# A change to a kernel

A Trainium2 kernel in raw Bass. Each change is traced through the code before it is run; then its result is given, and at the end why.

## The inputs

From the reference program:

~~~python
D_MODEL = 1024
BATCH = 1
SEQ = 512
DEPTH = 1
N_META = 16
BLOCK_Q = 128
EPS = 1e-6
NEG_INF = -1e30
SSM_WIDTH = D_MODEL // 2
SSM_GROUP = 16
SSM_GROUPS = SSM_WIDTH // SSM_GROUP
SSM_STATE = 64
DT_MIN = 1e-3
DT_MAX = 1e-1
ATT_HEADS = 4
QK_DIM = 64
V_DIM = 2 * QK_DIM
ATT_WIDTH = ATT_HEADS * V_DIM
QK_COLS = ATT_HEADS * 2 * QK_DIM
IN_COLS = SSM_WIDTH + 2 * QK_COLS + ATT_WIDTH + 2 * D_MODEL
SPLITS = (SSM_WIDTH,
          SSM_WIDTH + QK_COLS,
          SSM_WIDTH + 2 * QK_COLS,
          SSM_WIDTH + 2 * QK_COLS + ATT_WIDTH,
          SSM_WIDTH + 2 * QK_COLS + ATT_WIDTH + D_MODEL)
D_FF = ((8 * D_MODEL // 3 + 127) // 128) * 128
CONV_W = 3
DEPTH_2 = 2
GLA_HEADS = 4
GLA_DK = D_MODEL // 2 // GLA_HEADS
GLA_DV = D_MODEL // GLA_HEADS
GLA_GATE_RANK = 16
GLA_TAU = 16.0
GLA_CHUNK = 64
NSA_HEADS = 16
NSA_GROUPS = 4
NSA_HPG = NSA_HEADS // NSA_GROUPS
NSA_HEAD_DIM = D_MODEL // NSA_HEADS
CMP_BLOCK = 32
CMP_STRIDE = 16
CMP_HIDDEN = 256
SLC_BLOCK = 64
def setup_inputs(seed=0):
    out = dict(first_inputs(seed))
    for name, value in second_inputs(seed + 1).items():
        if name != "x":
            out[name + "_2"] = value
    return out
def setup_inputs(seed=0):
    import zlib
    import numpy as np
    out = dict(_drawn_inputs(seed))
    spreads = {}
    factors = {'ssm_a_re': 200.0,
     'ssm_glu_b': 8.0,
     'conv_b': 3.193,
     'gla_norm_g_2': 3.464,
     'nsa_cmp_pe_2': 3.792,
     'ssm_a_im': 10.739,
     'ssm_log_dt': 2.73,
     'ssm_b_re': 11.721,
     'ssm_b_im': 19.061,
     'ssm_c_re': 11.363,
     'ssm_c_im': 14.065}
    for name, (base, spread) in spreads.items():
        noise = np.random.default_rng([zlib.crc32(name.encode()), seed]).standard_normal(out[name].shape)
        drawn = base * np.exp(spread * noise) if base else spread * noise
        out[name] = __import__('jax').numpy.asarray(drawn.astype(out[name].dtype))
    for name, factor in factors.items():
        out[name] = (out[name] * factor).astype(out[name].dtype)
    return out
~~~

## The kernel

This version passes the check below. Parts that the changes do not touch are left out, as marked.

~~~python
from contextlib import ExitStack, contextmanager
import math
import numpy as np
import concourse.bass as bass
from concourse import mybir
F32 = mybir.dt.float32
I32 = mybir.dt.int32
U32 = mybir.dt.uint32
ALU = mybir.AluOpType
ACT = mybir.ActivationFunctionType
AX = mybir.AxisListType
P = 128
D = 1024
KD = D // P
SEQ = 512
META = 16
T1 = SEQ + META
HALF = T1 // 2
TT = SEQ // P
EPS = 1e-6
LN_EPS = 1e-5
# ... lines 22 to 29 left out
GH = 4
NH = 16
NG = 4
NCMP = 31
# ... lines 34 to 39 stand in the diff
    eye = np.eye(P, dtype=np.float32)
    c["ident"] = eye
    half = np.zeros((P, P), np.float32)
    half[:64, :64] = half[64:, 64:] = 1 / 64
    c["mean64"] = half
# ... lines 45 to 71 left out
    s["cos"], s["sin"] = rope(np.arange(SEQ))
    s["coscmp"], s["sincmp"] = rope(end)
    swap = np.zeros((P, P), np.float32)
    for b in (0, 64):
        for k in range(8):
# ... lines 77 to 86 stand in the diff
        for n in names:
            w = d[n].shape[1]
            out[n] = (at, at + w)
            at += w
# ... lines 91 to 98 left out
        ins.then_inc(self.sem, 1)
        self.eng.wait_ge(self.sem, self.n)
class Weights:
    def __init__(self, ring, landed, used):
# ... lines 103 to 108 stand in the diff
        self.total[n % RING] += 16 * len(parts)
        self.target.append(self.total[n % RING])
        return n
    def slot(self, n):
        return self.ring[:, n % RING, :]
    def retire(self, n, ins):
        ins.then_inc(self.used, 1)
        self.n_used += 1
        self.free[n] = (self.used, self.n_used)
    def retired_by(self, n, sem, value):
        self.free[n] = (sem, value)
# ... lines 120 to 129 stand in the diff
def slab_view(k, w):
    return lambda s: s[:, 0:k * w].rearrange("p (k w) -> p k w", k=k)
def tile_of(v, r=P):
    return v[0:r]
TILES1 = [(P, t, META + P * t) for t in range(TT)] + [(META, TT, 0)]
TILES2 = [(P, t, P * t) for t in range(TT)]
HALVES = ((0, HALF), (HALF, T1))
class Program:
    def __init__(self, nc, A, places1, places2, root):
        self.nc, self.A, self.p1, self.p2, self.root, self.stage_sems = nc, A, places1, places2, root, []
        self.ps = root.enter_context(nc.psum_tensor("ps", [P, 8, 512], F32))
# ... lines 141 to 150 stand in the diff
            yield ctx
    def recycle_semaphores(self):
        self.nc.clear_and_free_semaphores(self.stage_sems)
        self.stage_sems = []
        self.nc.all_engine_barrier()
    def sem(self, name):
        s = self.nc.alloc_semaphore(name=name)
        self.stage_sems.append(s)
        return s
    def sems(self, tag, *names):
        return [self.sem(f"{tag}_{x}") for x in names]
    def sb(self, ctx, name, shape, dt=F32):
        return ctx.enter_context(self.nc.sbuf_tensor(name, shape, dt))
    def const(self, which, name):
        a, b = (self.p1 if which == 1 else self.p2)[name]
        return self.A[f"const{which}"][:, a:b]
    def fm_slabs(self, w, c0, n, width=256):
        k = w.shape[0] // P
        return [self.W.add((slab_view(k, width), w[:, c0 + i * width:c0 + (i + 1) * width]
                            .rearrange("(k p) w -> p k w", p=P))) for i in range(n)]
    def tm_slabs(self, w, c0=0):
        return [self.W.add((slab_view(2, D), w[i * 256:(i + 1) * 256, c0:c0 + D]
                            .rearrange("(k p) w -> p k w", p=P))) for i in range(w.shape[0] // 256)]
    def cmp_slabs(self, w):
        return [self.W.add(*[(lambda s, h=h: s[64 * h:64 * h + 64, :].rearrange("p (k w) -> p k w", k=8),
# ... lines 176 to 191 stand in the diff
        self.n_glu = self.fm_slabs(A["ssm_glu_w"][0], 0, 1, 512)
        self.n_so, self.n_ao = [], []
        for i in range(2):
            self.n_so += self.fm_slabs(A["w_ssm_out"][0], i * 512, 1, 512)
            self.n_ao += self.fm_slabs(A["w_att_out"][0], i * 512, 1, 512)
# ... lines 197 to 208 left out
        self.n_moe = [self.moe_slabs(0)]
# ... lines 210 to 217 left out
    def fm_product(self, slab, kt, w, col, rhs, spans, done, m=P):
        v = slab_view(kt, w)(self.W.slot(slab))
        for bank, a, b in spans:
            for k in range(kt):
                ins = self.nc.tensor.matmul(self.ps[0:m, bank, 0:b - a], v[:, k, col:col + m], rhs(k, a, b),
                                            start=(k == 0), stop=(k == kt - 1))
        ins.then_inc(done, 1)
        return ins
    def tm_product(self, pe, slabs, lhsT, done, before=0, bank_free=None):
        n = 2 * len(slabs)
        for i, s in enumerate(slabs):
            self.W.arrived(pe, s)
            v = slab_view(2, D)(self.W.slot(s))
            for kk in range(2):
                k = 2 * i + kk
                for t in range(TT):
# ... lines 234 to 239 left out
                    if k == n - 1:
                        ins.then_inc(done, 1)
# ... lines 242 to 245 left out
    def norm_stage(self, tag, tiles, src, dst, dstT, kind, gam, bet, eps, loads=(), to_dram=None):
        nc, ps, W = self.nc, self.ps, self.W
        with self.new_stage() as ctx:
# ... lines 249 to 253 left out
            loaded, epsset, centred, rs, normed, turned, evac, dve_own, act_own = self.sems(
# ... lines 255 to 257 left out
            def _(act):
# ... lines 259 to 274 left out
                for i, (r, t, c0) in enumerate(tiles):
                    for hf in range(2):
                        act.wait_ge(turned, 2 * i + hf + 1)
                        v = ps[:, (2 * i + hf) % 8, :].rearrange("p (k c) -> p k c", k=4)[:, :, 0:r]
                        nc.scalar.copy(dstT[:, 4 * hf:4 * hf + 4, c0:c0 + r], v).then_inc(evac, 1)
# ... lines 280 to 324 left out
            def _(sp):
                W.send(sp)
                if to_dram is not None:
                    for i, (r, t, c0) in enumerate(tiles):
                        sp.wait_ge(normed, i + 1)
                        sp.dma_start(to_dram[t * P:(t + 1) * P, :], dst[:, t, :]).then_inc(self.out_stored, 16)
                    sp.wait_ge(self.out_stored, 16 * n)
    def s5_prepare(self, m, first_loads):
        nc, ps, W, A = self.nc, self.ps, self.W, self.A
        with self.new_stage() as ctx:
            ident = self.ident
# ... lines 336 to 343 left out
            loaded, par, padded, turned, sin_in, sin_out, own = self.sems(
# ... lines 345 to 362 left out
            def _(act):
                for to, frm in loads:
                    act.dma_start(to, frm).then_inc(loaded, 16)
                act.wait_ge(sin_in, 1)
                nc.scalar.activation(v["sn"], v["r"], ACT.Sin).then_inc(sin_out, 1)
                nc.scalar.activation(v["sh"], v["r"], ACT.Sin, scale=0.5).then_inc(sin_out, 1)
                for i in range(4):
                    act.wait_ge(turned, i + 1)
                    nc.scalar.copy(m["s5m"][:, i, :, :], ps[:, i, :].rearrange("p (t c) -> p t c", t=4))
            @block.vector
            def _(dve):
# ... lines 374 to 379 left out
                def reduce_by(x, parts):
                    src = x
                    for c in parts:
                        link(V.scalar_tensor_tensor(v["r"], v["kf"], -c, src, ALU.mult, ALU.add))
                        src = v["r"]
# ... lines 385 to 444 left out
            def _(pe):
                pe.wait_ge(loaded, 16 * (len(loads) + len(first_loads)))
                pe.wait_ge(padded, 1)
                for i in range(4):
                    for t in range(4):
                        src = bpad[:, i, 4 * t:4 * t + 4].rearrange("p j g c -> p (j g c)") if i < 2 else \
                            cpad[:, i - 2, t].rearrange("p g c -> p (g c)")
                        ins = nc.tensor.transpose(ps[:, i, t * P:(t + 1) * P], src, ident[:])
                    ins.then_inc(turned, 1)
            @block.sync
            def _(sp):
                for to, frm in first_loads:
                    sp.dma_start(to, frm).then_inc(loaded, 16)
                sp.wait_ge(loaded, 16 * (len(loads) + len(first_loads)))
                W.send(sp)
    def project_and_s5(self, m):
        nc, ps, W = self.nc, self.ps, self.W
# ... lines 462 to 565 left out
            def _(sp):
                W.send(sp)
    def qk_norm_stage(self, m):
        nc, ps, W, A = self.nc, self.ps, self.W, self.A
# ... lines 570 to 656 left out
            def _(sp):
                W.send(sp)
    def diff_attention(self, m):
        nc, ps, W = self.nc, self.ps, self.W
        units = [(hd, i) for hd in range(H1) for i in range(TT + 1)]
# ... lines 662 to 772 left out
            def _(sp):
                W.send(sp)
    def mix_stage(self, m):
        nc, ps, W, A = self.nc, self.ps, self.W, self.A
# ... lines 777 to 906 left out
            def _(sp):
                W.send(sp)
    def ffn_stage(self, hT, gT):
        nc, ps, W, A, h = self.nc, self.ps, self.W, self.A, self.h
# ... lines 911 to 985 left out
            def _(sp):
                W.send(sp)
    def first_block(self, stop=None):
        A, sb = self.A, self.sb
        with ExitStack() as ctx:
            m = {"hT": sb(ctx, "hT", [P, KD, T1]), "s5m": sb(ctx, "s5m", [P, 4, 4, P]),
                 "pw": sb(ctx, "pw", [P, 3, PAIRS, SC]), "dcol": sb(ctx, "dcol", [P, 4])}
            with ExitStack() as mid:
                m["qkvT"] = sb(mid, "qkvT", [P, 16, T1])
                m["gateT"] = sb(mid, "gateT", [P, 16, T1])
# ... lines 996 to 1021 left out
    def gla_project(self, m):
        nc, ps, W, A = self.nc, self.ps, self.W, self.A
        with self.new_stage() as ctx:
            sb = self.sb
            xT, qd, kn, kt = m["xT"], m["qd"], m["kn"], m["kt"]
# ... lines 1027 to 1031 left out
            X, mn, e = (sb(ctx, n, [P, GH, SEQ]) for n in ("gl_x", "gl_mn", "gl_e"))
# ... lines 1033 to 1093 left out
            def _(dve):
# ... lines 1095 to 1103 left out
                for hd in range(GH):
# ... lines 1105 to 1110 left out
                    V.tensor_tensor(mn[:, hd].rearrange("p (n t) -> p n t", t=64), c3,
                                    c3[:, :, 63:64].broadcast_to([P, 8, 64]), ALU.subtract).then_inc(dd_done, 1)
                dve.wait_ge(qk_out, 8)
                for hd in range(GH):
                    dve.wait_ge(eb_done, 2 * hd + 2)
                    V.tensor_copy(m["dec"][:, hd, :], e[:, hd].rearrange("p (n t) -> p n t", t=64)[:, :, 63]).then_inc(own, 1)
                    V.scalar_tensor_tensor(qd[:, hd], qd[:, hd], float(P) ** -0.5, e[:, hd], ALU.mult, ALU.mult).then_inc(own, 1)
# ... lines 1118 to 1123 left out
            def _(sp):
                W.send(sp)
    def gla_chunks(self, m):
        nc, ps, W = self.nc, self.ps, self.W
        with self.new_stage() as ctx:
# ... lines 1129 to 1134 left out
            loaded, zeroed, kt_done, kt_out, s_done, s_out, kv_done, st_done, o_done, o_out = self.sems(
                "gc", "loaded", "zeroed", "kt_done", "kt_out", "s_done", "s_out", "kv_done", "st_done", "o_done", "o_out")
            units = [(n, hd) for n in range(8) for hd in range(GH)]
            N = len(units)
            block = ctx.enter_context(nc.Block())
            def rows(n):
                return slice(64 * (n % 2), 64 * (n % 2) + 64)
            @block.tensor
            def _(pe):
# ... lines 1144 to 1148 left out
                for it in range(N + 2):
                    if it < N:
                        n, hd = units[it]
                        c = slice(64 * n, 64 * n + 64)
                        if it >= 2:
                            pe.wait_ge(s_out, it - 1)
# ... lines 1155 to 1162 left out
                    if u >= 0:
                        n, hd = units[u]
                        pe.wait_ge(s_out, u + 1)
# ... lines 1166 to 1176 left out
            def _(act):
                act.dma_start(mask[:], self.const(2, "glamask")).then_inc(loaded, 16)
                for t in range(TT):
                    act.wait_ge(kt_done, t + 1)
                    nc.scalar.copy(ktok[:, t, :], ps[:, t, :]).then_inc(kt_out, 1)
                for t in range(TT):
                    for hd in range(GH):
                        act.wait_ge(o_done, GH * (2 * t + 1) + hd + 1)
                        nc.scalar.copy(o[:, t, 256 * hd:256 * hd + 256], ps[:, 2 + hd, 0:256])\
                            .then_inc(o_out, 1)
            @block.vector
            def _(dve):
                V = nc.vector
                V.memset(S[:], 0.0).then_inc(zeroed, 1)
                dve.wait_ge(zeroed, 1)
                dve.wait_ge(loaded, 16)
                for it in range(N):
# ... lines 1194 to 1197 left out
                    V.copy_predicated(S[rows(n), it % 4, :], mask[rows(n), :].bitcast(U32), ps[rows(n), it % 2, 0:64])\
                        .then_inc(s_out, 1)
# ... lines 1200 to 1210 left out
            def _(sp):
                W.send(sp)
    def gla_out(self, m):
        nc, ps, W, A, h = self.nc, self.ps, self.W, self.A, self.h
        with self.new_stage() as ctx:
# ... lines 1216 to 1221 left out
            loaded, start, rs, o_ready, turned, t_out, y_done, y_out, own, actown = self.sems(
# ... lines 1223 to 1225 left out
            def _(pe):
                for t in range(TT):
                    pe.wait_ge(o_ready, t + 1)
                    for k in range(KD):
                        ins = nc.tensor.transpose(ps[:, 2 * t + k // 4, (k % 4) * P:(k % 4) * P + P], o[:, t, k * P:(k + 1) * P],
                                                  self.ident[:])
                    ins.then_inc(turned, 1)
                pe.wait_ge(t_out, TT)
                self.tm_product(pe, self.n_go, lambda k, t: oT[:, k, P * t:P * (t + 1)], y_done)
            @block.scalar
            def _(act):
                act.dma_start(gn[:], A["gla_norm_g_2"][0].partition_broadcast(P)).then_inc(loaded, 16)
# ... lines 1238 to 1245 left out
                for t in range(TT):
                    act.wait_ge(turned, t + 1)
                    nc.scalar.copy(oT[:, :, P * t:P * (t + 1)],
                                   ps[:, 2 * t:2 * t + 2, :].rearrange("p b (k c) -> p (b k) c", k=4)).then_inc(t_out, 1)
            @block.vector
            def _(dve):
                link = Chain(dve, own)
                V = nc.vector
                V.memset(eps[:], LN_EPS).then_inc(start, 1)
# ... lines 1255 to 1261 left out
                for t in range(TT):
                    dve.wait_ge(y_done, t + 1)
                    x = h[:, t, :].rearrange("p (a c) -> p a c", a=2)
                    V.scalar_tensor_tensor(x, x, ALPHA, ps[:, 2 * t:2 * t + 2, :], ALU.mult, ALU.add).then_inc(y_out, 1)
# ... lines 1266 to 1272 stand in the diff
            wr = sb(ctx, tag + "_wr", [P, KD, NE])
# ... lines 1274 to 1291 stand in the diff
                pe.wait_ge(loaded, 16 * len(loads))
                for t in range(TT):
                    for k in range(KD):
# ... lines 1295 to 1343 stand in the diff
                V = nc.vector
                def rank(dst, x, n, below):
                    link(V.memset(beats[:, :, 0:n, :], 0.0))
                    for c in range(4):
                        for a, b, op in ((0, c, ALU.is_gt), (c + 1, 4, ALU.is_ge)):
                            if a < b:
                                link(V.tensor_tensor(beats[:, c, 0:n, a:b], x[:, :, c:c + 1].broadcast_to([P, n, b - a]),
                                                     x[:, :, a:b], op))
                    for c in range(1, 4):
# ... lines 1353 to 1359 stand in the diff
                rank(by4(sel), by4(biased), 16, 2.0)
# ... lines 1361 to 1404 stand in the diff
                m = {"xT": xT, "qd": sb(gl, "qd", [P, GH, SEQ]), "kn": sb(gl, "kn", [P, GH, SEQ]),
                     "kt": sb(gl, "kt", [P, GH, SEQ]), "v": sb(gl, "gv", [P, TT, D]), "r": sb(gl, "gr", [P, TT, D]),
                     "dec": sb(gl, "dec", [P, GH, 8])}
                self.gla_project(m)
                m["o"] = sb(gl, "go", [P, TT, D])
                self.gla_chunks(m)
# ... lines 1411 to 1421 stand in the diff
            self.norm_stage("l1", TILES2, h, h, xT, "ln", g, b, LN_EPS, loads=ln_loads(0, 1))
            self.nsa(xT)
            if stop == "nsa":
# ... lines 1425 to 1431 stand in the diff
        with ExitStack() as ctx:
            m = {"xT": xT, "qT": sb(ctx, "nqT", [P, KD, SEQ]), "kd": sb(ctx, "nkd", [P, 2, NG, SEQ]),
                 "vsw": sb(ctx, "nvsw", [P, TT, 512]), "gates": sb(ctx, "ngates", [P, TT, 48]),
# ... lines 1435 to 1441 left out
    def nsa_project(self, m):
        nc, ps, W, A = self.nc, self.ps, self.W, self.A
        with self.new_stage() as ctx:
            sb = self.sb
            xT, kd = m["xT"], m["kd"]
            raw = sb(ctx, "np_raw", [P, 2, SEQ])
            t2 = sb(ctx, "np_t2", [P, 2, SEQ])
# ... lines 1449 to 1452 left out
            loaded, pr_done, raw_out, sw_done, rope_done, kc_out, v_done, v_out, g_done, g_out, dup, own, cosd = self.sems(
# ... lines 1454 to 1466 left out
            def _(pe):
# ... lines 1468 to 1510 left out
                ins.then_inc(g_done, 1)
                W.retired_by(self.n_gate, g_done, 1)
            @block.scalar
            def _(act):
                for to, frm in loads:
                    act.dma_start(to, frm).then_inc(loaded, 16)
                for it, (kind, n, i, what) in enumerate(tiles):
                    if kind == "rope":
# ... lines 1519 to 1523 left out
                        nc.scalar.copy(raw[:, r % 2], ps[:, it % 4, :]).then_inc(raw_out, 1)
                for t in range(TT):
                    act.wait_ge(v_done, t + 1)
                    nc.scalar.copy(m["vsw"][:, t, :], ps[:, (6 + t) % 8, :]).then_inc(v_out, 1)
                act.wait_ge(g_done, 1)
# ... lines 1529 to 1531 left out
            def _(dve):
# ... lines 1533 to 1536 left out
                for it, (kind, n, i, what) in enumerate(tiles):
                    if kind == "flat":
                        dve.wait_ge(pr_done, it + 1)
                        src = ps[:, it % 4, :].rearrange("p (n t) -> p n t", t=16)
# ... lines 1541 to 1554 left out
                    V.scalar_tensor_tensor(t2[:, 0], raw[:, s], scale, cos[:], ALU.mult, ALU.mult).then_inc(cosd, 1)
# ... lines 1556 to 1558 left out
                    if what[0] == "q":
                        V.tensor_tensor(m["qT"][:, what[1], :], t2[:, 0], t2[:, 1], ALU.add).then_inc(rope_done, 1)
# ... lines 1561 to 1573 left out
            def _(sp):
                W.send(sp)
                for j in range(2):
                    for i in range(2):
                        sp.wait_ge(rope_done, 8 + 2 * j + i + 1)
                        for g in range(2):
                            a, b = slice(64 * g, 64 * g + 64), slice(64 - 64 * g, 128 - 64 * g)
                            sp.dma_start(kd[b, j, 2 * i + g, :], kd[a, j, 2 * i + g, :]).then_inc(dup, 16)
                sp.wait_ge(dup, 16 * 8)
    def nsa_compress(self, m):
        nc, ps, W, A = self.nc, self.ps, self.W, self.A
        with self.new_stage() as ctx:
# ... lines 1586 to 1591 left out
            t1 = sb(ctx, "cm_t1", [P, 2 * C2])
            cs = sb(ctx, "cm_cs", [P, 2 * NCMP])
            swap = sb(ctx, "cm_swap", [P, P])
            loaded, h_done, h_out, k_done, k_out, sw_done, v_done, v_out, own = self.sems(
# ... lines 1596 to 1604 left out
            def _(pe):
                for kv in range(2):
                    for q in range(4):
# ... lines 1608 to 1610 left out
                        for p8 in range(8):
                            pos = 8 * q + p8
                            half, p16 = divmod(pos, 16)
# ... lines 1614 to 1640 left out
            def _(act):
                for to, frm in loads:
                    act.dma_start(to, frm).then_inc(loaded, 16)
                for kv in range(2):
                    act.wait_ge(h_done, kv + 1)
                    nc.scalar.activation(h1[:, kv].rearrange("p k a c -> p (k a) c"), ps[:, 4 * kv:4 * kv + 4, 0:C2], ACT.Silu)\
                        .then_inc(h_out, 1)
                act.wait_ge(k_done, 1)
                nc.scalar.copy(raw[:], ps[:, 0, 0:2 * C2]).then_inc(k_out, 1)
                act.wait_ge(v_done, 1)
                nc.scalar.copy(m["vc"][:].rearrange("p g d -> p (g d)"), ps[0:NCMP, 1, 0:256]).then_inc(v_out, 1)
            @block.vector
            def _(dve):
# ... lines 1654 to 1657 left out
                def by4(x):
                    return x.rearrange("p (g n) -> p g n", g=4)
# ... lines 1660 to 1667 left out
            def _(sp):
                W.send(sp)
    def nsa_attention(self, m):
        nc, ps, W = self.nc, self.ps, self.W
        with self.new_stage() as ctx:
# ... lines 1673 to 1681 left out
            loaded, s_done, c_read, maxed, exped, w_done, t_done, t_out, o_done, o_out, own = self.sems(
# ... lines 1683 to 1685 left out
            units = [(hd, i) for hd in range(NH) for i in range(TT)]
# ... lines 1687 to 1790 left out
            def _(sp):
                W.send(sp)
    def nsa_out(self, m):
        nc, ps, W, h = self.nc, self.ps, self.W, self.h
# ... lines 1795 to 1798 left out
            def _(pe):
                self.tm_product(pe, self.n_no, lambda k, t: m["xT"][:, k, P * t:P * (t + 1)], y_done)
            @block.vector
            def _(dve):
                for t in range(TT):
                    dve.wait_ge(y_done, t + 1)
                    x = h[:, t, :].rearrange("p (a c) -> p a c", a=2)
                    nc.vector.scalar_tensor_tensor(x, x, ALPHA, ps[:, 2 * t:2 * t + 2, :], ALU.mult, ALU.add).then_inc(y_out, 1)
            @block.sync
            def _(sp):
                W.send(sp)
def build(nc, A, out, places1, places2, stop=None):
# ... lines 1811 to 1819 left out
                def _(sp):
                    for n in range(K.W.sent - RING, K.W.sent):
                        K.W.arrived(sp, n)
# ... lines 1823 to 1830 left out
    arrays, A = {}, {}
# ... lines 1832 to 1836 left out
        A[name] = nc.dram_tensor(f"in_{name}", a.shape, _mybir.dt.from_np(a.dtype), kind="ExternalInput").ap()
# ... lines 1838 to 1841 left out
~~~

## The check

Each version is built for the chip and then run in the instruction-level simulator with its race detector on. The run must end, and the outputs must be finite and agree with the reference within bounds. A version can fail by a data race, a semaphore race, a deadlock, NaN or inf, wrong values, a read of memory that it has not written, or a refusal by the build. The simulator fills memory that was never written with NaN and refuses most reads of bytes that still belong to an earlier tile.

## Change 1, to the kernel above

~~~diff
--- before.py
+++ after.py
@@ -34,6 +34,9 @@
 NE = 16
 ALPHA = 4 ** 0.25
 EG = 4
+NGRP = NE // EG
+NB = SEQ // P + NGRP - 1
+XROW = D + EG
 RING = 6
 def constants():
     c = {}
@@ -77,10 +80,8 @@
             swap[b + k + 8, b + k] = 1
             swap[b + k, b + 8 + k] = 1
     s["swap"] = swap
-    pick = np.zeros((P, NE, P), np.float32)
-    for e in range(NE):
-        pick[e, e] = 1
-    s["pick"] = pick.reshape(P, -1)
+    s["before"] = (np.arange(P)[:, None] < np.arange(P)[None]).astype(np.float32)
+    s["block"] = np.broadcast_to(np.arange(NB, dtype=np.float32), (P, NB))
     c2 = np.concatenate(list(s.values()), 1)
     def places(d, names):
         at, out = 0, {}
@@ -103,6 +104,7 @@
         self.ring, self.landed, self.used = ring, landed, used
         self.parts, self.target, self.total = [], [], [0] * RING
         self.sent, self.n_used, self.free = 0, 0, {}
+        self.held = None
     def add(self, *parts):
         n = len(self.parts)
         self.parts.append(parts)
@@ -120,10 +122,12 @@
     def send(self, sp):
         while self.sent < len(self.parts) and (self.sent < RING or self.sent - RING in self.free):
             n = self.sent
+            if n == self.held:
+                break
             if n >= RING:
                 sp.wait_ge(*self.free[n - RING])
             for view, src in self.parts[n]:
-                sp.dma_start(view(self.slot(n)), src).then_inc(self.landed[n % RING], 16)
+                sp.dma_start(view(self.slot(n)), src() if callable(src) else src).then_inc(self.landed[n % RING], 16)
             self.sent += 1
     def arrived(self, pe, n):
         pe.wait_ge(self.landed[n % RING], self.target[n])
@@ -141,10 +145,14 @@
         self.ring = self.sb(root, "ring", [P, RING, 2048])
         self.ident = self.sb(root, "ident", [P, P])
         self.h = self.sb(root, "h", [P, TT + 1, D])
+        self.x_slots = nc.dram_tensor("x_slots", (NB * P, XROW), F32).ap()
+        self.y_slots = nc.dram_tensor("y_slots", (NB * P, D), F32).ap()
         self.W = Weights(self.ring, self.sems("slab_landed", *range(RING)), self.sem("slab_used"))
         self.out_stored = self.sem("out_stored")
         self.stage_sems = []
+        self.group = [None] * NB
         self.weight_order()
+        self.W.held = self.n_moe[0][0][0]
     @contextmanager
     def new_stage(self):
         with ExitStack() as ctx:
@@ -176,16 +184,22 @@
                               w[i * 512:(i + 1) * 512, :].rearrange("(k p) w -> p k w", p=64)) for h in range(2)])
                 for i in range(4)]
     def moe_slabs(self, l):
-        groups = []
-        for g in range(NE // EG):
-            gu, dn = [], []
-            for e in range(g * EG, g * EG + EG):
-                gu.append((self.fm_slabs(self.A["moe_w_gate_2"][l, e], 0, 1)[0],
-                           self.fm_slabs(self.A["moe_w_up_2"][l, e], 0, 1)[0]))
-            for e in range(g * EG, g * EG + EG):
-                dn += self.tm_slabs(self.A["moe_w_down_2"][l, e])
-            groups.append((gu, dn))
-        return groups
+        units = []
+        for blk in range(NB):
+            for e in range(EG):
+                def expert(name, blk=blk, e=e):
+                    return self.A[name][l][bass.ds(self.group[blk] * EG + e, 1)]
+                slabs = []
+                for half in range(2):
+                    slabs.append(self.W.add(*[
+                        (lambda s, j=j: s.rearrange("p (k w) -> p k w", k=4)[:, :, 256 * j:256 * j + 256],
+                         lambda name=name, half=half, expert=expert: expert(name)[:, 512 * half:512 * half + 512, :]
+                         .rearrange("o (k p) w -> p (o k) w", p=P))
+                        for j, name in enumerate(("moe_w_gate_2", "moe_w_up_2"))]))
+                slabs.append(self.W.add((slab_view(2, D), lambda expert=expert: expert("moe_w_down_2")
+                                         .rearrange("o (k p) w -> p (o k) w", p=P))))
+                units.append(slabs)
+        return units
     def weight_order(self):
         A = self.A
         self.n_in = self.fm_slabs(A["w_in"][0], 0, 16)
@@ -1266,7 +1280,7 @@
             @block.sync
             def _(sp):
                 W.send(sp)
-    def moe_stage(self, tag, groups, xT, pick):
+    def moe_stage(self, tag, units, next_held, xT, first):
         nc, ps, W, A, h = self.nc, self.ps, self.W, self.A, self.h
         with self.new_stage() as ctx:
             sb = self.sb
@@ -1274,18 +1288,33 @@
             br = sb(ctx, tag + "_br", [P, NE])
             s, biased, sel, w, gate = (sb(ctx, f"{tag}_{n}", [P, TT * NE]) for n in ("s", "biased", "sel", "w", "gate"))
             beats = sb(ctx, tag + "_beats", [P, 4, 16, 4])
-            gs = sb(ctx, tag + "_gs", [P, 16])
-            gsel = sb(ctx, tag + "_gsel", [P, 16])
+            gs, gsel, place = (sb(ctx, f"{tag}_{n}", [P, 16]) for n in ("gs", "gsel", "place"))
             ws = sb(ctx, tag + "_ws", [P, 2, TT])
-            gateT = sb(ctx, tag + "_gateT", [NE, SEQ])
-            sg, t1 = (sb(ctx, f"{tag}_{n}", [P, 2, SEQ]) for n in ("sg", "t1"))
-            hT = sb(ctx, tag + "_hT", [P, 2 * EG, SEQ])
-            loaded, lg_done, s_out, gate_done, gt_done, gt_out, gu_done, b_done, sg_out, h_done, y_done, y_out, own = self.sems(
-                tag, "loaded", "lg_done", "s_out", "gate_done", "gt_done", "gt_out", "gu_done", "b_done", "sg_out",
-                "h_done", "y_done", "y_out", "own")
+            before, ones = sb(ctx, tag + "_before", [P, P]), sb(ctx, tag + "_ones", [P, P])
+            count, nblk, first_blk = (sb(ctx, f"{tag}_{n}", [P, NGRP]) for n in ("count", "nblk", "first_blk"))
+            blockno, gidf = sb(ctx, tag + "_blockno", [P, NB]), sb(ctx, tag + "_gidf", [P, NB])
+            gid = sb(ctx, tag + "_gid", [P, NB], I32)
+            slotf = sb(ctx, tag + "_slotf", [P, TT])
+            slot = sb(ctx, tag + "_slot", [P, TT], U32)
+            rows = sb(ctx, tag + "_rows", [P, TT, XROW])
+            xb = sb(ctx, tag + "_xb", [P, 2, XROW])
+            gw = sb(ctx, tag + "_gw", [P, 2, EG])
+            xbT = sb(ctx, tag + "_xbT", [P, 2, KD, P])
+            sg = sb(ctx, tag + "_sg", [P, 2, 256])
+            hb = sb(ctx, tag + "_hb", [P, 2, 256])
+            hT = sb(ctx, tag + "_hT", [P, 2, 2, P])
+            yb = sb(ctx, tag + "_yb", [P, 2, D])
+            yg = sb(ctx, tag + "_yg", [P, TT, D])
+            (loaded, zeroed, ones_set, rows_in, lg_done, s_out, g_done, cum_done, gid_done, slot_done, sent, xt_done, xt_out,
+             gu_done, sg_out, h_done, t_done, t_out, d_done, y_out, y_in, h_out, own) = self.sems(
+                tag, "loaded", "zeroed", "ones_set", "rows_in", "lg_done", "s_out", "g_done", "cum_done", "gid_done", "slot_done",
+                "sent", "xt_done", "xt_out", "gu_done", "sg_out", "h_done", "t_done", "t_out", "d_done",
+                "y_out", "y_in", "h_out", "own")
+            x_in, y_stored = self.sems(tag + "_x_in", 0, 1), self.sems(tag + "_y_stored", 0, 1)
             loads = [(wr[:], A["moe_w_router_2"].rearrange("(k p) e -> p k e", p=P)),
-                     (br[:], A["moe_b_router_2"].partition_broadcast(P))]
-            NGR = len(groups)
+                     (br[:], A["moe_b_router_2"].partition_broadcast(P)),
+                     (before[:], self.const(2, "before")), (blockno[:], self.const(2, "block"))]
+            NU = len(units)
             block = ctx.enter_context(nc.Block())
             @block.tensor
             def _(pe):
@@ -1295,49 +1324,135 @@
                         ins = nc.tensor.matmul(ps[:, 0, NE * t:NE * (t + 1)], xT[:, k, P * t:P * (t + 1)], wr[:, k, :],
                                                start=(k == 0), stop=(k == KD - 1))
                 ins.then_inc(lg_done, 1)
-                pe.wait_ge(gate_done, 1)
-                for t in range(TT):
-                    ins = nc.tensor.transpose(ps[0:NE, 7, P * t:P * (t + 1)], gate[:, NE * t:NE * (t + 1)], self.ident[:])
-                ins.then_inc(gt_done, 1)
-                for g, (gu, dn) in enumerate(groups):
-                    for e, slabs in enumerate(gu):
-                        ee = g * EG + e
-                        for i in range(2):
-                            y = 2 * ee + i
-                            if e == 0 and g:
-                                pe.wait_ge(y_out, TT * (g - 1) + i + 1)
-                            if y >= 2:
-                                pe.wait_ge(h_done, y - 1)
-                            else:
-                                pe.wait_ge(s_out, 1)
-                            b = 2 * (y % 2)
-                            for j, n in enumerate(slabs):
-                                W.arrived(pe, n)
-                                self.fm_product(n, KD, 256, i * P, lambda k, a, c: xT[:, k, a:c], [(b + j, 0, SEQ)], gu_done)
-                                if i == 1:
-                                    W.retired_by(n, gu_done, 2 * y + j + 1)
-                            if i == 0:
-                                if e == 0 and g:
-                                    pe.wait_ge(y_out, TT * (g - 1) + 3)
-                                if ee == 0:
-                                    pe.wait_ge(gt_out, 1)
-                                nc.tensor.matmul(ps[:, 4 + ee % 2, :], pick[:, ee, :], gateT[:], start=True, stop=True)\
-                                    .then_inc(b_done, 1)
-                    pe.wait_ge(h_done, 2 * EG * (g + 1))
-                    if g:
-                        pe.wait_ge(y_out, TT * g)
-                    self.tm_product(pe, dn, lambda k, t: hT[:, k, P * t:P * (t + 1)], y_done, before=TT * g)
+                pe.wait_ge(g_done, 1)
+                pe.wait_ge(ones_set, 1)
+                for t in range(TT):
+                    nc.tensor.matmul(ps[:, 1, 4 * t:4 * t + 4], before[:], gsel[:, 4 * t:4 * t + 4], start=True, stop=(t == 0))
+                    for t2 in range(t):
+                        nc.tensor.matmul(ps[:, 1, 4 * t:4 * t + 4], ones[:], gsel[:, 4 * t2:4 * t2 + 4], start=False,
+                                         stop=(t2 == t - 1))
+                for t in range(TT):
+                    ins = nc.tensor.matmul(ps[:, 1, 16:20], ones[:], gsel[:, 4 * t:4 * t + 4], start=(t == 0), stop=(t == TT - 1))
+                ins.then_inc(cum_done, 1)
+                def turn_x(blk, q):
+                    if q == 0:
+                        pe.wait_ge(x_in[blk % 2], 16 * (blk // 2 + 1))
+                    if 2 * blk + q:
+                        pe.wait_ge(xt_out, 2 * blk + q)
+                    for k in range(4):
+                        ins = nc.tensor.transpose(ps[:, 7, P * k:P * (k + 1)], xb[:, blk % 2, P * (4 * q + k):P * (4 * q + k + 1)],
+                                                  self.ident[:])
+                    ins.then_inc(xt_done, 1)
+                turn_x(0, 0)
+                turn_x(0, 1)
+                for it in range(NU + 2):
+                    if it < NU:
+                        blk, e = divmod(it, EG)
+                        if e == 0:
+                            pe.wait_ge(xt_out, 2 * blk + 2)
+                        if it >= 2:
+                            pe.wait_ge(h_done, it - 1)
+                        elif it == 1:
+                            pe.wait_ge(slot_done, 1)
+                        for half in range(2):
+                            n = units[it][half]
+                            W.arrived(pe, n)
+                            v = slab_view(4, 512)(W.slot(n))
+                            for k in range(4):
+                                ins = nc.tensor.matmul(ps[:, it % 2, :], xbT[:, blk % 2, 4 * half + k, :], v[:, k, :],
+                                                       start=(half == 0 and k == 0), stop=(half == 1 and k == 3))
+                            if half == 0:
+                                W.retire(n, ins)
+                        ins.then_inc(gu_done, 1)
+                        W.retired_by(n, gu_done, it + 1)
+                        if e in (1, 2) and blk + 1 < NB:
+                            turn_x(blk + 1, e - 1)
+                    u = it - 1
+                    if 0 <= u < NU:
+                        pe.wait_ge(h_done, u + 1)
+                        if u:
+                            pe.wait_ge(t_out, u)
+                        for k in range(2):
+                            ins = nc.tensor.transpose(ps[:, 2, P * k:P * (k + 1)], hb[:, u % 2, P * k:P * (k + 1)], self.ident[:])
+                        ins.then_inc(t_done, 1)
+                    u = it - 2
+                    if u >= 0:
+                        blk, e = divmod(u, EG)
+                        n = units[u][2]
+                        W.arrived(pe, n)
+                        pe.wait_ge(t_out, u + 1)
+                        if e == 0 and blk >= 2:
+                            pe.wait_ge(y_out, blk - 1)
+                        v = slab_view(2, D)(W.slot(n))
+                        for k in range(2):
+                            for hf in range(2):
+                                ins = nc.tensor.matmul(ps[:, 3 + 2 * (blk % 2) + hf, :], hT[:, u % 2, k, :],
+                                                       v[:, k, 512 * hf:512 * hf + 512], start=(e == 0 and k == 0),
+                                                       stop=(e == EG - 1 and k == 1))
+                        ins.then_inc(d_done, 1)
+                        W.retired_by(n, d_done, u + 1)
             @block.scalar
             def _(act):
                 for to, frm in loads:
                     act.dma_start(to, frm).then_inc(loaded, 16)
+                for t in range(TT):
+                    nc.scalar.copy(rows[:, t, 0:D], h[:, t, :]).then_inc(rows_in, 1)
                 act.wait_ge(lg_done, 1)
                 nc.scalar.activation(s[:], ps[:, 0, 0:TT * NE], ACT.Sigmoid).then_inc(s_out, 1)
-                for y in range(2 * NE):
-                    act.wait_ge(gu_done, 2 * y + 1)
-                    if y >= 2:
-                        act.wait_ge(h_done, y - 1)
-                    nc.scalar.activation(sg[:, y % 2], ps[:, 2 * (y % 2), :], ACT.Silu).then_inc(sg_out, 1)
+                def load_x(blk):
+                    if blk >= 2:
+                        act.wait_ge(xt_done, 2 * (blk - 1))
+                        act.wait_ge(h_done, EG * (blk - 1))
+                    act.dma_start(xb[:, blk % 2, :], self.x_slots[P * blk:P * (blk + 1), :]).then_inc(x_in[blk % 2], 16)
+                def copy_x(blk, q):
+                    act.wait_ge(xt_done, 2 * blk + q + 1)
+                    nc.scalar.copy(xbT[:, blk % 2, 4 * q:4 * q + 4, :].rearrange("p k c -> p (k c)"), ps[:, 7, :])\
+                        .then_inc(xt_out, 1)
+                act.wait_ge(sent, 16 * (TT + (NB if first else 0)))
+                load_x(0)
+                load_x(1)
+                copy_x(0, 0)
+                copy_x(0, 1)
+                for it in range(NU + 1):
+                    if it < NU:
+                        blk, e = divmod(it, EG)
+                        act.wait_ge(gu_done, it + 1)
+                        if it >= 2:
+                            act.wait_ge(h_done, it - 1)
+                        nc.scalar.activation(sg[:, it % 2], ps[:, it % 2, 0:256], ACT.Silu).then_inc(sg_out, 1)
+                        if e in (1, 2) and blk + 1 < NB:
+                            copy_x(blk + 1, e - 1)
+                    u = it - 1
+                    if u >= 0:
+                        act.wait_ge(t_done, u + 1)
+                        if u >= 2:
+                            act.wait_ge(d_done, u - 1)
+                        nc.scalar.copy(hT[:, u % 2].rearrange("p k c -> p (k c)"), ps[:, 2, 0:256]).then_inc(t_out, 1)
+                        if u % EG == EG - 1 and u // EG + 2 < NB:
+                            load_x(u // EG + 2)
+            @block.gpsimd
+            def _(pool):
+                if first:
+                    nc.gpsimd.memset(yg[:, 0:2, :], 0.0).then_inc(zeroed, 1)
+                    pool.wait_ge(zeroed, 1)
+                    z = yg[:, 0:2, :].rearrange("p a c -> p (a c)")[:, 0:XROW]
+                    for blk in range(NB):
+                        pool.dma_start(self.x_slots[P * blk:P * (blk + 1), :], z).then_inc(sent, 16)
+                base = 16 * NB if first else 0
+                if first:
+                    pool.wait_ge(sent, base)
+                pool.wait_ge(slot_done, 1)
+                for t in range(TT):
+                    nc.gpsimd.indirect_dma_start(self.x_slots, bass.IndirectOffsetOnAxis(slot[:, t:t + 1], 0),
+                                                 rows[:, t, :], None).then_inc(sent, 16)
+                for blk in range(NB):
+                    pool.wait_ge(y_out, blk + 1)
+                    pool.dma_start(self.y_slots[P * blk:P * (blk + 1), :], yb[:, blk % 2, :]).then_inc(y_stored[blk % 2], 16)
+                for i in range(2):
+                    pool.wait_ge(y_stored[i], 16 * ((NB + 1 - i) // 2))
+                for t in range(TT):
+                    nc.gpsimd.indirect_dma_start(yg[:, t, :], None, self.y_slots,
+                                                 bass.IndirectOffsetOnAxis(slot[:, t:t + 1], 0)).then_inc(y_in, 16)
             @block.vector
             def _(dve):
                 link = Chain(dve, own)
@@ -1353,7 +1468,8 @@
                         link(V.tensor_tensor(beats[:, 0, 0:n, :], beats[:, 0, 0:n, :], beats[:, c, 0:n, :], ALU.add))
                     link(V.tensor_scalar(dst, beats[:, 0, 0:n, :], below, None, ALU.is_lt))
                 def by4(x, n=16):
-                    return x[:].rearrange("p (a b) -> p a b", a=n)
+                    return x[:, :].rearrange("p (a b) -> p a b", a=n)
+                V.memset(ones[:], 1.0).then_inc(ones_set, 1)
                 dve.wait_ge(loaded, 16 * len(loads))
                 dve.wait_ge(s_out, 1)
                 link(V.tensor_tensor(by4(biased, TT), by4(s, TT), br[:].unsqueeze(1).broadcast_to([P, TT, NE]), ALU.add))
@@ -1361,44 +1477,71 @@
                 link(V.tensor_tensor(w[:], sel[:], biased[:], ALU.mult))
                 link(V.reduce_sum(gs[:], by4(w), AX.X))
                 rank(by4(gsel, 4), by4(gs, 4), 4, 1.0)
+                link(V.tensor_copy(place[:], gsel[:]))
+                link(V.tensor_copy(gs[:], gsel[:]))
+                V.tensor_copy(count[:, 0:1], gsel[:, 0:1]).then_inc(g_done, 1)
+                dve.wait_ge(g_done, 1)
                 link(V.tensor_tensor(w[:], sel[:], s[:], ALU.mult))
-                link(V.tensor_tensor(by4(w), by4(w), gsel[:].unsqueeze(2).broadcast_to([P, 16, 4]), ALU.mult))
+                link(V.tensor_tensor(by4(w), by4(w), gs[:].unsqueeze(2).broadcast_to([P, 16, 4]), ALU.mult))
                 link(V.reduce_sum(ws[:, 0], by4(w, TT), AX.X))
                 link(V.reciprocal(ws[:, 1], ws[:, 0]))
-                V.tensor_tensor(by4(gate, TT), by4(w, TT), ws[:, 1].unsqueeze(2).broadcast_to([P, TT, NE]), ALU.mult)\
-                    .then_inc(gate_done, 1)
-                dve.wait_ge(gt_done, 1)
-                V.tensor_copy(gateT[:], ps[0:NE, 7, :]).then_inc(gt_out, 1)
-                for y in range(2 * NE):
-                    g, u = divmod(y, 2 * EG)
-                    dve.wait_ge(sg_out, y + 1)
-                    dve.wait_ge(gu_done, 2 * y + 2)
-                    dve.wait_ge(b_done, y // 2 + 1)
-                    if y:
-                        dve.wait_ge(h_done, y)
-                    link(V.tensor_tensor(t1[:, y % 2], sg[:, y % 2], ps[:, 2 * (y % 2) + 1, :], ALU.mult))
-                    V.tensor_tensor(hT[:, u, :], t1[:, y % 2], ps[:, 4 + (y // 2) % 2, :], ALU.mult).then_inc(h_done, 1)
-                    if u == 2 * EG - 1:
-                        for t in range(TT):
-                            dve.wait_ge(y_done, TT * g + t + 1)
-                            if g:
-                                dve.wait_ge(y_out, TT * (g - 1) + t + 1)
-                            x = h[:, t, :].rearrange("p (a c) -> p a c", a=2)
-                            V.scalar_tensor_tensor(x, x, ALPHA if g == 0 else 1.0, ps[:, 2 * t:2 * t + 2, :],
-                                                   ALU.mult, ALU.add).then_inc(y_out, 1)
+                link(V.tensor_tensor(by4(gate, TT), by4(w, TT), ws[:, 1].unsqueeze(2).broadcast_to([P, TT, NE]), ALU.mult))
+                link(V.reduce_sum(rows[:, :, D:XROW], gate[:].rearrange("p (t g e) -> p t e g", t=TT, g=NGRP), AX.X))
+                dve.wait_ge(cum_done, 1)
+                link(V.tensor_copy(count[:], ps[:, 1, 16:20]))
+                link(V.tensor_scalar(nblk[:], count[:], 0.0, None, ALU.is_gt))
+                for k in range(1, SEQ // P):
+                    link(V.scalar_tensor_tensor(nblk[:], count[:], float(P * k), nblk[:], ALU.is_gt, ALU.add))
+                link(V.memset(first_blk[:], 0.0))
+                for g in range(1, NGRP):
+                    link(V.tensor_tensor(first_blk[:, g:g + 1], first_blk[:, g - 1:g], nblk[:, g - 1:g], ALU.add))
+                link(V.tensor_scalar(gidf[:], blockno[:], first_blk[:, 1:2], None, ALU.is_ge))
+                for g in range(2, NGRP):
+                    link(V.scalar_tensor_tensor(gidf[:], blockno[:], first_blk[:, g:g + 1], gidf[:], ALU.is_ge, ALU.add))
+                V.tensor_copy(gid[:], gidf[:]).then_inc(gid_done, 1)
+                link(V.tensor_scalar(first_blk[:], first_blk[:], float(P), None, ALU.mult))
+                link(V.tensor_tensor(by4(gs, TT), by4(ps[:, 1, 0:16], TT), first_blk[:].unsqueeze(1).broadcast_to([P, TT, NGRP]),
+                                     ALU.add))
+                link(V.tensor_tensor(gs[:], gs[:], place[:], ALU.mult))
+                link(V.reduce_sum(slotf[:], by4(gs, TT), AX.X))
+                dve.wait_ge(rows_in, TT)
+                V.tensor_copy(slot[:], slotf[:]).then_inc(slot_done, 1)
+                for it in range(NU):
+                    blk, e = divmod(it, EG)
+                    dve.wait_ge(sg_out, it + 1)
+                    if e == 0:
+                        dve.wait_ge(x_in[blk % 2], 16 * (blk // 2 + 1))
+                        link(V.tensor_copy(gw[:, blk % 2, :], xb[:, blk % 2, D:XROW]))
+                    if it >= 2:
+                        dve.wait_ge(t_done, it - 1)
+                    V.scalar_tensor_tensor(hb[:, it % 2], sg[:, it % 2], gw[:, blk % 2, e:e + 1], ps[:, it % 2, 256:512],
+                                           ALU.mult, ALU.mult).then_inc(h_done, 1)
+                    done = [it - 3] if it < NU - 1 else [it]
+                    for u in done:
+                        if u >= 0 and u % EG == EG - 1:
+                            blk = u // EG
+                            dve.wait_ge(d_done, u + 1)
+                            if blk >= 2:
+                                dve.wait_ge(y_stored[blk % 2], 16 * (blk // 2))
+                            V.tensor_copy(yb[:, blk % 2, :].rearrange("p (a c) -> p a c", a=2),
+                                          ps[:, 3 + 2 * (blk % 2):5 + 2 * (blk % 2), :]).then_inc(y_out, 1)
+                for t in range(TT):
+                    dve.wait_ge(y_in, 16 * TT)
+                    V.scalar_tensor_tensor(h[:, t, :], h[:, t, :], ALPHA, yg[:, t, :], ALU.mult, ALU.add).then_inc(h_out, 1)
             @block.sync
             def _(sp):
+                sp.wait_ge(gid_done, 1)
+                self.group = [sp.value_load(gid[0:1, b:b + 1], min_val=0, max_val=NGRP - 1) for b in range(NB)]
+                W.held = next_held
                 W.send(sp)
     def second_block(self, out, stop=None):
         A, sb = self.A, self.sb
         with ExitStack() as ctx:
             xT = sb(ctx, "xT", [P, KD, SEQ])
-            pick = sb(ctx, "pick", [NE, NE, P])
             g, b = sb(ctx, "ln_g", [P, D]), sb(ctx, "ln_b", [P, D])
             h = self.h
             def ln_loads(i, j):
                 return [(g[:], A["ln_g_2"][i, j].partition_broadcast(P)), (b[:], A["ln_b_2"][i, j].partition_broadcast(P))]
-            pa, pb = self.p2["pick"]
             self.recycle_semaphores()
             self.norm_stage("x0", TILES2, h, None, xT, None, None, None, 0.0)
             with ExitStack() as gl:
@@ -1411,11 +1554,10 @@
                 self.gla_out(m)
             if stop == "gla":
                 return
-            pick_load = [(pick[:], A["const2"][0:NE, pa:pb].rearrange("p (e c) -> p e c", e=NE))]
-            self.norm_stage("l0", TILES2, h, h, xT, "ln", g, b, LN_EPS, loads=ln_loads(0, 0) + pick_load)
+            self.norm_stage("l0", TILES2, h, h, xT, "ln", g, b, LN_EPS, loads=ln_loads(0, 0))
             if stop == "ln0":
                 return
-            self.moe_stage("m0", self.n_moe[0], xT, pick)
+            self.moe_stage("m0", self.n_moe[0], self.n_moe[1][0][0], xT, True)
             if stop == "moe0":
                 return
             self.recycle_semaphores()
@@ -1425,7 +1567,7 @@
                 return
             self.recycle_semaphores()
             self.norm_stage("l2", TILES2, h, h, xT, "ln", g, b, LN_EPS, loads=ln_loads(1, 0))
-            self.moe_stage("m1", self.n_moe[1], xT, pick)
+            self.moe_stage("m1", self.n_moe[1], None, xT, False)
             self.norm_stage("l3", TILES2, h, h, None, "ln", g, b, LN_EPS, loads=ln_loads(1, 1), to_dram=out[0])
     def nsa(self, xT):
         A, sb, h = self.A, self.sb, self.h
~~~

### Trace

1. Hunks, in order.
- Constants: `NGRP`=4, `NB`=4+4-1=7, `XROW`=1028. `pick` leaves const2; `before` [128,128] and `block` [128,7] enter.
- `Weights`: `held`, a stop in `send`, and sources that may be callables.
- `Program`: DRAM `x_slots` (896x1028) and `y_slots` (896x1024), `group`, and `held` set to the first m0 slab.
- `moe_slabs`: 28 units of three slabs at runtime expert indices.
- `moe_stage`: new buffers, 27 semaphores, banks 0-7, scatter and gather on Pool.
- DVE routing; SP `value_load`; `second_block` calls with `next_held`.

2. Routing. `rank(..., 4, 1.0)` keeps one group per token. Does `NB` suffice? The sum of ceil(count/128) over four groups holding 512 tokens is at most 7. `nblk` is (count>0) plus the comparisons at 128, 256 and 384, which is that ceiling. `gidf` adds three comparisons, so it stays in 0..3, within `max_val=NGRP - 1`. Spare blocks take group 3; their rows are zero in m0 and old finite rows in m1, and no token gathers them.

3. Prefix in bank 1. Each t starts columns 4t..4t+3 with `start=True`. The Trainium skill's PSUM page says such a start clears the bank's written bits but not its data. Could t=1 destroy t=0? Column group 0 is already complete and only its data is read later. Adds for t=3 hit columns 12..15, started by the immediately preceding group. Columns 16..19 follow the same rule. `before[p,m]`=p<m gives an exclusive count, so each slot is unique and below 896.

4. DVE chain. `slot` is written after `dve.wait_ge(rows_in, TT)`, and columns D..1027 of `rows` come from a linked `reduce_sum`. `slot_done` therefore covers both halves of `rows` for the scatter. `gsel` is complete before `g_done`; `ones` has `ones_set`. PE rewrites bank 0 only after `x_in`, which follows `sent`, `slot_done` and the sigmoid. Bank 1 also waits for `slot_done`.

5. DRAM slots. m0 writes 7 zero blocks: `sent`=112, awaited by Pool. Four scatters bring 176, the value in `act.wait_ge(sent, 16 * (TT + (NB if first else 0)))`. In m1 the total is 64. The four scatters are mutually unordered, but their rows are distinct by step 3. Whether the detector sees individual rows cannot be read here; this leaves a residual risk. `z` is the first 1028 of 2048 zeroed elements, and `yg` is overwritten only after 112.

6. Unit pipeline, it=0, 1, 2, 14, 27.
- it=0 uses bank 0, it=1 bank 1; it=2 waits `h_done` 1, which follows the Act read through `sg_out` and the DVE read itself.
- it=14 is blk 3, e=2: it writes bank 0 after `h_done` 13, then `turn_x(4,1)` uses bank 7 after `xt_out` 9.
- Act `copy_x(4,1)` follows `gu_done` 15, so block 2's reads of the same `xbT` half are over.
- Transpose u=13 waits `t_out` 13; down u=12 begins block 3 in banks 5 and 6 after `y_out` 2, block 1's evacuation.
- it=27 lets DVE wait `d_done` 28, reached by PE at trip 29, after all 28 `h_done` are already issued. No cycle closes there.

7. Buffer reuse. `sg` waits `h_done` it-1; `hb` waits `t_done` it-1; `hT` waits `d_done` u-1. `load_x(2)` waits `xt_done` 2 and `h_done` 4, so PE and the DVE `gw` copy have left `xb[0]`. `yb` at blk 2 waits `y_stored[0]` 16. Final values are 64 and 48, equal to four and three stores. These close.

8. Operands. `hb` takes `sg` and a pointer scalar from SBUF and one PSUM input; Pool touches only SBUF and DRAM. The weight view merges `(o k)` with o of size 1; the printed lines do not show how the rearrange treats its stride. Added SBUF is roughly 65 KiB against about 34 KiB removed, far from the limit.

9. Ring within a stage. Slabs 3it and 3it+1 need the first two slabs of unit it-2; slab 3it-1 needs down it-3, finished at PE trip it-1. Thus trip it never needs a slab whose slot it must itself free. No deadlock inside the stage.

10. What does `held` move? Formerly the first six MoE slabs were sent as soon as their slots freed, in an earlier stage. Now `if n == self.held: break` leaves them until the MoE SP block, and only there does `sp.wait_ge(*self.free[n - RING])` execute. For m0, the slots come from GLA slabs; `recycle_semaphores` ran before x0 and next runs after m0, so their semaphores still hold final values.

11. For m1 the order is nsa, `self.recycle_semaphores()`, l2, then `moe_stage("m1", ...)`. The last slabs before m1 include the four of `n_no`, consumed in `nsa_out` through `tm_product`. If a `free` entry names a stage semaphore, that semaphore has passed through `self.nc.clear_and_free_semaphores(self.stage_sems)` before SP waits on it.

12. Does such an entry exist? `W.retired_by(self.n_gate, g_done, 1)` shows stage semaphores used as retirement tokens. The retirement lines of `tm_product` are left out. Its final matmuls carry `ins.then_inc(done, 1)`, and it takes `before`, formerly `TT * g`, a base count for `done`. The removed down-projection call had no retirement outside it. This points to the last slab being retired by `done`, but does not prove it. An entry through `self.used` would be safe, since `slab_used` is allocated before `stage_sems` is emptied.

13. Consequence if the entry is (`y_done`, 4): m1's sixth slab, half 2 of unit 1's weights, waits for 4 on a cleared semaphore. `nsa_out` no longer increments it. If it has not been given out again, SP stops, PE stops at `W.arrived`, and nothing ends. If it is reused, foreign increments could meet the wait. The old code issued that wait before the clear.

14. Weighing. Arithmetic, banks and buffers of the new stage close. The strongest fault is the deferred wait across the recycle before m1, resting on left-out retirement lines; a hang is its likeliest form, with a foreign increment second. Scatter ordering in the detector and the size-1 rearrange are smaller risks. The forecast is a hang in the second MoE stage, with considerable room for a pass if `tm_product` retires through `slab_used`.

Verdict before the run: it deadlocks (chance of passing: 42 in 100).

### Result

The version deadlocked.

~~~text
DeadlockException: Deadlock detected!
simulate(): machine quiescent with 25 timeline(s) still parked — deadlock:
  Core 0: SP is stuck at I-15508 (FusedRegOps, just before kernel.py:130): cm_h_done (Sem131) is 0 and must be >= 2. Everything found on this core that adds to it has run; PE I-9793 (Matmult, kernel.py:1760) is the last in program order.
  Core 0: PE is stuck at I-13535 (Matmult, kernel.py:1362): slab_landed_3 (Sem103) is 736 and must be >= 768. SP I-14778 (DMACopy, kernel.py:130) would add 16, but comes 1 instruction af
~~~

## Trying a fix

Steps 10 to 13 found this fault; the semaphore differs. `cm_h_done` (0, wanted 2) comes from `nsa_compress` and was cleared before `l2`. PE likely waits for an `m1` slab at `slab_landed_3` (736, wanted 768); that line is cut. SP must perform the wait before the clear.

~~~diff
--- before.py
+++ after.py
@@ -106,4 +106,5 @@
         self.sent, self.n_used, self.free = 0, 0, {}
         self.held = None
+        self.waited = RING
     def add(self, *parts):
         n = len(self.parts)
@@ -125,9 +126,13 @@
             if n == self.held:
                 break
-            if n >= RING:
+            if n >= self.waited:
                 sp.wait_ge(*self.free[n - RING])
+                self.waited = n + 1
             for view, src in self.parts[n]:
                 sp.dma_start(view(self.slot(n)), src() if callable(src) else src).then_inc(self.landed[n % RING], 16)
             self.sent += 1
+        while self.sent == self.held and self.waited < len(self.parts) and self.waited - RING in self.free:
+            sp.wait_ge(*self.free[self.waited - RING])
+            self.waited += 1
     def arrived(self, pe, n):
         pe.wait_ge(self.landed[n % RING], self.target[n])
~~~

`send` still withholds the DMAs at `held`, but SP now waits for each of the six slots in the stage that retires its old slab, before any clear. `waited` keeps it from waiting again in the MoE stage, and program order on SP still puts the later DMA after those reads. These are the waits the old code made, so a new cycle is unlikely. The main risk is a fault in `m1` that the hang hid, such as a race or wrong values. Chance of passing: 82 in 100.

The patched version passed the check.

The run confirms that the parked wait is gone and that no further fault shows in the simulator; the patched version was not run on a chip. The patch cures the fault: SP takes each release before the clear, and the DMAs stay held until `gid` is read. It gives up no part of the change, though SP again waits in the earlier stages. The `__init__` and `send` hunks were tested only together.

## Why change 1 failed

The rule that decides the case: a wait recorded in `free` counts only until its semaphore is cleared. It comes from `clear_and_free_semaphores` in `recycle_semaphores`, while `free` keeps the old pair of semaphore and count. Before the change the same recycle stood there, but the unheld `send` could issue those waits in the `nsa` stages, ahead of the clear. On a chip (not run) SP would wait just as long, since the code clears a semaphore that nothing raises again.

The trace in hindsight. The mechanism was reached: step 11 decided it, a held slab's wait crossing the clear before l2. Steps 12 and 13 rested on left-out retirement lines and guessed `y_done` from `nsa_out`; the message names `cm_h_done`, from `nsa_compress`.

Step 13 is false in "m1's sixth slab, half 2 of unit 1's weights": with three slabs a unit the sixth is unit 1's down slab, which has one part, while PE's count is short by 32, the two parts of a gate/up slab. Step 3 also misnames a start: columns 12..15 are started by the first matmul of t=3 itself, not by the preceding group, and its conclusion holds.

The result settles that a stage semaphore sat in `free` and that it was not raised again. Step 14's scatter and size-1 rearrange doubts are eased by the patched version, which keeps both and passed; the chip stays open there.

To carry over. When a change delays a build-time-recorded wait, check whether a semaphore clear now falls between the recorded increment and the wait. This applies where, as here, slot-release tokens may name stage semaphores.
